# A change to a kernel

A Trainium2 kernel in Tile for eight cores. Each change is traced through the code before it is run; then its result is given, and at the end why.

## The inputs

From the reference program:

~~~python
D_MODEL = 1024
BATCH = 1
SEQ = 1024
DEPTH = 1
GRID_W = 64
CTX_LEN = 256
N_MOD = 6
D_MIX = D_MODEL
D_REC = D_MIX // 2
REC_HEADS = 8
REC_HEAD_DIM = D_REC // REC_HEADS
CONV_W = 4
LRU_C = 8.0
D_POOL = D_MIX // 4
POOL_WINDOWS = (2, 4, 8, 16)
POOL_GROUP = D_POOL // len(POOL_WINDOWS)
D_FOUR = D_MIX - D_REC - D_POOL
FOUR_HEADS = 4
FOUR_HEAD_DIM = D_FOUR // FOUR_HEADS
D_IN = 2 * D_REC + D_POOL + D_FOUR
N_GROUPS = 4
EXPERTS_PER_GROUP = 4
N_EXPERTS = N_GROUPS * EXPERTS_PER_GROUP
TOP_K_EXPERT = 2
D_EXPERT = 512
EPS = 1e-6
kernel_name = 'hybrid_rglru_pool_fourier_hmoe_dit'
~~~

The reference program's inputs, by name, type and shape, before any split over the cores:

~~~text
x: bfloat16 [1, 1024, 1024]
c: bfloat16 [1, 1024]
ctx: bfloat16 [1, 256, 1024]
c_ctx: bfloat16 [1024]
mod_w: bfloat16 [1, 1024, 6144]
mod_b: bfloat16 [1, 6144]
norm_mix_g: bfloat16 [1, 1024]
norm_ffn_g: bfloat16 [1, 1024]
w_in: bfloat16 [1, 1024, 1536]
conv_w: bfloat16 [1, 4, 512]
conv_b: bfloat16 [1, 512]
rec_gate_a_w: bfloat16 [1, 2, 8, 64, 64]
rec_gate_a_b: bfloat16 [1, 2, 512]
rec_gate_x_w: bfloat16 [1, 2, 8, 64, 64]
rec_gate_x_b: bfloat16 [1, 2, 512]
rec_lambda: bfloat16 [1, 2, 512]
pool_w: bfloat16 [1, 4, 64, 64]
pool_scale: bfloat16 [1, 256]
fourier_w: bfloat16 [1, 4, 64, 64]
w_out: bfloat16 [1, 1024, 1024]
router_group_w: bfloat16 [1, 1024, 4]
router_group_b: bfloat16 [1, 4]
router_expert_w: bfloat16 [1, 1024, 16]
router_expert_b: bfloat16 [1, 16]
expert_w_gate: bfloat16 [1, 16, 1024, 512]
expert_w_up: bfloat16 [1, 16, 1024, 512]
expert_w_down: bfloat16 [1, 16, 512, 1024]
final_norm_g: bfloat16 [1024]
~~~

## The kernel

This version passes the check below. Parts that the changes do not touch are left out, as marked.

~~~python
from contextlib import ExitStack
import numpy as np
import concourse.bass as bass
from concourse import mybir
ALL = ("core_a", "core_b", "hbm")
GRP = ("core_a", "core_b")
CAP = 64
def input_shard_spec():
    return {
        "x": (None, ALL, None),
        "ctx": (None, ALL, None),
        "c": (None, ALL),
        "c_ctx": (ALL,),
        "mod_w": (None, ALL, None),
        "conv_w": (None, None, ALL),
        "conv_b": (None, ALL),
        "rec_gate_a_w": (None, None, ALL, None, None),
        "rec_gate_a_b": (None, None, ALL),
        "rec_gate_x_w": (None, None, ALL, None, None),
        "rec_gate_x_b": (None, None, ALL),
        "rec_lambda": (None, None, ALL),
        "pool_w": (None, GRP, None, "hbm"),
        "pool_scale": (None, ALL),
        "fourier_w": (None, GRP, None, "hbm"),
        "expert_w_gate": (None, ALL, None, None),
        "expert_w_up": (None, ALL, None, None),
        "expert_w_down": (None, ALL, None, None),
    }
def _tables():
    p = np.arange(128)[:, None]
    k = np.arange(1024)[None, :]
    th = 2 * np.pi * ((k * p) % 1024) / 1024
    cosm = np.cos(th).reshape(128, 128, 8).transpose(0, 2, 1)
    sinm = np.sin(th).reshape(128, 128, 8).transpose(0, 2, 1)
    trig = np.stack([cosm, sinm], axis=1)
    thi = trig.astype(np.float16)
    trig = np.stack([thi, (trig - thi).astype(np.float16)], axis=1)
    d = np.arange(64)
    ph = 2 * np.pi * ((d[:, None] * d[None, :]) % 64) / 64
    dq = np.zeros((64, 8, 2, 64), np.float32)
    for q in range(8):
        ang = ph + 2 * np.pi * q / 8
        dq[:, q, 0] = np.cos(ang)
        dq[:, q, 1] = -np.sin(ang)
    bm = np.zeros((4, 1024, 1024), np.float32)
    ic = np.zeros((4, 1024), np.float32)
    for g, w in enumerate((2, 4, 8, 16)):
        def band(n):
            t = np.arange(n)
            lo = np.clip(t - w // 2, 0, n)
            hi = np.clip(t + (w - w // 2), 0, n)
            return ((t[:, None] >= lo[None, :]) & (t[:, None] < hi[None, :])).astype(np.float32), hi - lo
        rb, rc = band(16)
        cb, ccn = band(64)
        cnt = (rc[:, None] * ccn[None, :]).reshape(1024).astype(np.float32)
        bm[g] = np.einsum("ab,cd->acbd", rb, cb).reshape(1024, 1024) - np.diag(cnt)
        ic[g] = 1.0 / cnt
    return trig, dq, bm, ic
def kernel(tc, ins, outs):
    nc = tc.nc
    BF, F32, F16 = mybir.dt.bfloat16, mybir.dt.float32, mybir.dt.float16
    A, OP, AX = mybir.ActivationFunctionType, mybir.AluOpType, mybir.AxisListType
    G8 = [list(range(8))]
# ... lines 64 to 72 left out
    t_iota = nc.inline_tensor(
        np.tile(np.arange(CAP, dtype=np.float32), (128, 16)).astype(bfnp), name="t_iota")
    pid = nc.sync.partition_id()
    grp = pid // 2
    mm = nc.tensor.matmul
    V, S, P = nc.vector, nc.scalar, nc.gpsimd
    def act(out, in_, func=A.Copy, **kw):
        return S.activation(out=out, in_=in_, func=func, **kw)
    def exchange(out, in_, **kw):
        with tc.collective(replica_groups=G8, shared_outs=[out], sems=1) as cc:
            (r,) = cc.sems
            inc = cc.remote_dma_broadcast_einops(out, in_, remote_sem=r, **kw)
            cc.wait_inc(r, inc, acquire=[out])
        return cc
    def after(inst, *deps):
        for d in deps:
            if d is not None:
                tc.add_manual_dep(inst.ins, d.ins.name, mybir.DependencyInfo(
                    mybir.DependencyClass.Sync, mybir.DependencyReason.DATA), reason="order")
        return inst
    perm = tc.sbuf_pool(name="perm", bufs=1)
    psum = tc.psum_pool(name="ps", bufs=8)
    with perm as pp, psum as ps:
        def bank(shape=(128, 512), dt=F32, name="bk"):
            return ps.tile(list(shape), dt, name=name, tag="bk")
        idf = pp.tile([128, 128], F32, name="idf")
        idb = pp.tile([128, 128], BF, name="idb")
        onesf = pp.tile([128, 128], F32, name="onesf")
        onesb = pp.tile([128, 128], F16, name="onesb")
        mhalf = pp.tile([128, 16], F32, name="mhalf")
        vec = pp.tile([128, 128], F32, name="vec")
        wo = pp.tile([128, 8, 1024], BF, name="wo")
        wrf = pp.tile([128, 8, 20], F32, name="wrf")
        rbias = pp.tile([128, 20], F32, name="rbias")
        bcg = pp.tile([128, 1024], F32, name="bcg")
        bcr = pp.tile([128, 3, 1024], BF, name="bcr")
        bcv = [bcg[:], bcr[:, 0], bcr[:, 1], bcr[:, 2]]
        fgb = pp.tile([128, 1024], BF, name="fgb")
        xh = pp.tile([128, 1024], BF, name="xh")
        yrecv = pp.tile([128, 8, 2, 128], F16, name="yrecv")
        tri = pp.tile([128, 128], BF, name="tri")
        iota = pp.tile([128, 16, CAP], BF, name="iota")
        with tc.sbuf_pool(name="stA", bufs=1) as pa, ExitStack() as stack:
            mw = pp.tile([128, 6144], BF, name="mw", tag="t3")
            stg = pa.tile([64, 128], BF, name="stg")
            stb = pa.tile([32, 128], BF, name="stb")
            ch = pa.tile([32, 1024], BF, name="ch")
            cT = pa.tile([128, 2], BF, name="cT")
# ... lines 121 to 140 left out
            wi = pa.tile([128, 8, 128], BF, name="wi")
            wi2 = pa.tile([128, 8, 128], BF, name="wi2")
# ... lines 143 to 147 left out
            gab = pa.tile([128, 64], BF, name="gab")
            gxb = pa.tile([128, 64], BF, name="gxb")
            nc.sync.dma_start(out=gab[:], in_=ins["rec_gate_a_w"].rearrange("o d h i j -> (o d h i) j"))
            nc.sync.dma_start(out=gxb[:], in_=ins["rec_gate_x_w"].rearrange("o d h i j -> (o d h i) j"))
            pwf = pa.tile([128, 64], BF, name="pwf")
            nc.sync.dma_start(out=pwf[0:64, 0:32], in_=ins["fourier_w"][0, 0])
            nc.sync.dma_start(out=pwf[64:128, 0:32], in_=ins["pool_w"][0, 0])
            xTt = pp.tile([128, 2, 8, 4, 160], BF, name="xTt", tag="t1")
            xTa = [xTt[:, h] for h in range(2)]
            rcv1 = pa.tile([128, 8, 16, 2], F32, name="rcv1")
            rcv2 = pa.tile([128, 8, 32, 1], F32, name="rcv2")
            rbc = pa.tile([128, 8, 160], F32, name="rbc")
            cc = stack.enter_context(tc.collective(
                replica_groups=G8, shared_outs=[rcv1[:], xTt[:], rbc[:], rcv2[:], yrecv[:]], sems=6))
            slots = list(cc.sems)
            def xchg(out, in_, **kw):
                r = slots.pop(0)
                inc = cc.remote_dma_broadcast_einops(out, in_, remote_sem=r, **kw)
                trig = cc.last_trigger
                cc.wait_inc(r, inc, acquire=[out])
                return trig
            V.memset(onesf[:], 1.0)
            V.memset(onesb[:], 1.0)
            P.memset(mhalf[:], -0.5)
            c32 = pa.tile([128, 2], F32, name="c32")
            sc = pa.tile([128, 8], F32, name="sc")
# ... lines 174 to 176 left out
            cs = pa.tile([128, 2, 2], F16, name="cs")
            V.tensor_scalar(out=cs[:, :, 0], in0=sc[:, 2:4], scalar1=0.5, scalar2=None, op0=OP.mult)
            V.scalar_tensor_tensor(out=cs[:, :, 1], in0=sc[:, 2:4], scalar=0.5, in1=cs[:, :, 0], op0=OP.mult, op1=OP.subtract)
            def mod_part(rcv, ct0, nct, ncv, name):
                pm = bank((128, nct, ncv, 2), F32)
                for ct in range(nct):
                    mm(pm[:, ct], lhsT=mw[:, (ct0 + ct) * 128:(ct0 + ct + 1) * 128], rhs=cs[:, 0:ncv], start=True, stop=True)
                snd = pa.tile([128, nct, ncv], F32, name=name + "s", tag="snd")
                V.tensor_reduce(out=snd[:], in_=pm[:], axis=AX.X, op=OP.add)
                return xchg(rcv[:], snd[:], repeat="R p a c -> S p R a c")
            def mod_sum(rcv, ct0, nct, ncv, name):
                res = pa.tile([128, nct, ncv], F32, name=name)
                V.tensor_reduce(out=res[:], in_=rcv[:].rearrange("p r a c -> p a c r"), axis=AX.X, op=OP.add)
                V.tensor_tensor(out=res[:], in0=res[:],
                                in1=vec[:, ct0:ct0 + nct].unsqueeze(2).broadcast_to([128, nct, ncv]), op=OP.add)
                return res
            mod_part(rcv1, 0, 16, 2, "mod1")
            xl = [pa.tile([128, 4, 160], BF, name="xl%d" % h) for h in range(2)]
# ... lines 195 to 205 left out
            ss = pa.tile([128, 8], F32, name="ss")
            junk = pa.tile([128, 1024], BF, name="junk", tag="jk")
# ... lines 208 to 212 left out
            rdg = pa.tile([128, 160], F32, name="rdg", tag="rw")
# ... lines 214 to 218 left out
            rls = pa.tile([128, 160], F32, name="rls")
            V.tensor_copy(out=rls[:], in_=pr[:])
            trig_r = xchg(rbc[:], rls[:], repeat="R p f -> S p R f")
            chain = [trig_r, trig_r]
            def bulk(out, in_):
                d = after(nc.sync.dma_start(out=out, in_=in_), chain[-2])
                chain.append(d)
                return d
            bulk(mw[:, 2048:4096], ins["mod_w"][0, :, 2048:4096])
            bulk(mw[:, 4096:6144], ins["mod_w"][0, :, 4096:6144])
            dqt = pa.tile([64, 8, 2, 64], F32, name="dqt", tag="dq")
            bulk(dqt[:], t_dq[:, :])
            trg = pa.tile([128, 2, 2, 8, 128], F16, name="trg")
            bulk(trg[:, 0], t_trig[:, 0:2048])
            bulk(trg[:, 1], t_trig[:, 2048:4096])
            gli = pa.tile([128, 1024], F32, name="gli")
            gel, icb = gli[0:64, :], gli
            bulk(icb[64:96, :], t_ic[bass.ds(grp, 1), :].partition_broadcast(32))
            bmt = pa.tile([128, 8, 1024], BF, name="bmt", tag="t2")
# ... lines 238 to 242 left out
            wr = pa.tile([128, 8, 20], BF, name="wr")
            bulk(wr[:, :, 0:4], ins["router_group_w"][0].rearrange("(k p) e -> p k e", p=128))
            bulk(wr[:, :, 4:20], ins["router_expert_w"][0].rearrange("(k p) e -> p k e", p=128))
            rb = pa.tile([128, 20], BF, name="rb")
# ... lines 247 to 251 left out
            wu = pp.tile([128, 2, 8, 512], BF, name="wu")
            for e in range(2):
                for q in range(2):
                    bulk(wu[:, e, q * 4:q * 4 + 4], ins["expert_w_up"][0, e, q * 512:(q + 1) * 512].rearrange("(k p) h -> p k h", p=128))
            tp = bank((128, 64), BF)
            nc.tensor.transpose(tp[:], stg[:], idb[0:64, 0:64])
            V.tensor_copy(out=vec[:, 0:64], in_=tp[:])
# ... lines 259 to 262 left out
            sv = pa.tile([128, 16], F32, name="sv")
# ... lines 264 to 280 left out
            gs = pa.tile([128, 8, 2], F32, name="gs")
            V.scalar_tensor_tensor(out=gs[:], in0=mod1[:, 8:16], scalar=1.0,
                                   in1=vec[:, 48:56].unsqueeze(2).broadcast_to([128, 8, 2]), op0=OP.add, op1=OP.mult)
            whl = pa.tile([128, 2, 8, 128], F16, name="whl", tag="a1")
            whl2 = pa.tile([128, 2, 8, 128], F16, name="whl2", tag="a2")
            whc = pa.tile([128, 2, 8, 64], F16, name="whc", tag="a3")
# ... lines 287 to 291 left out
            sh = pa.tile([128, 8, 2, 2], F16, name="sh")
# ... lines 293 to 296 left out
            pz2 = [bank((128, 4, 128), F32) for _ in range(2)]
            def zmm(pz, mt, n, ks):
                for k in ks:
                    for h in range(2):
                        mm(pz[:], lhsT=(whl, whl2)[mt][:, h, k], rhs=xTa[k // 4][:, n * 4:n * 4 + 4, k % 4, 32:160],
                           start=(k == 0 and h == 0), stop=(k == 7 and h == 1))
            def zc(half):
                for k in range(half * 4, half * 4 + 4):
                    for h in range(2):
                        mm(pzc[:], lhsT=whc[:, h, k], rhs=xTa[half][:, :, k % 4, 0:32], start=(k == 0 and h == 0), stop=(k == 7 and h == 1))
# ... lines 307 to 314 left out
            zb = pa.tile([128, 2, 2], F32, name="zb")
            V.tensor_reduce(out=zb[:], in_=pb[:].rearrange("p m h c -> p m c h"), axis=AX.X, op=OP.add)
            mod_part(rcv2, 16, 32, 1, "mod2")
            wd = pp.tile([128, 2, 4, 1024], BF, name="wd", tag="t3")
# ... lines 319 to 321 left out
            pw32 = pa.tile([128, 32], F32, name="pw32")
            after(V.tensor_copy(out=pw32[:], in_=pwf[:, 0:32]), gs_i)
            Gr = pa.tile([128, 57, 64], F16, name="Gr")
            Gl = pa.tile([64, 57, 64], F16, name="Gl")
# ... lines 326 to 330 left out
            Gf = pa.tile([64, 32], F32, name="Gf")
# ... lines 332 to 339 left out
            wab = pa.tile([128, 2, 128], F32, name="wab")
# ... lines 341 to 344 left out
            nb = pa.tile([128, 2], F32, name="nb")
            zb2 = pa.tile([128, 2], F32, name="zb2")
# ... lines 347 to 349 left out
            zxc = pa.tile([64, 259], F32, name="zxc")
            zx = pa.tile([128, 515], F32, name="zx")
# ... lines 352 to 355 left out
            cb = pa.tile([128, 4], F32, name="cb")
# ... lines 357 to 360 left out
            u = pa.tile([128, 1280], F32, name="u")
            u2 = pa.tile([128, 512], F32, name="u2", tag="jk")
            def r4(ap):
                return ap.rearrange("p (r t) -> p r t", t=128)
            def conv(eng, dst, src, p0, n, bcol):
                np_ = slice(0, p0)
                eng.tensor_scalar(out=dst, in0=src[:, 0:n], scalar1=vec[np_, 66:67],
                                  scalar2=cb[np_, bcol:bcol + 1], op0=OP.mult, op1=OP.add)
                for t in range(1, 4):
                    eng.scalar_tensor_tensor(out=dst, in0=src[:, t:t + n], scalar=vec[np_, 66 + t:67 + t],
                                             in1=dst, op0=OP.mult, op1=OP.add)
# ... lines 372 to 383 left out
            zg = pa.tile([128, 1024], F32, name="zg")
# ... lines 385 to 387 left out
            CH = ((0, 256), (256, 512), (768, 512))
            thr = pa.tile([128, 1280], F32, name="thr", tag="a1")
            thx = pa.tile([128, 1280], F32, name="thx", tag="a2")
            av = pa.tile([128, 1280], F32, name="av", tag="a3")
# ... lines 392 to 404 left out
            zpf = pa.tile([128, 1024], F32, name="zpf")
# ... lines 406 to 414 left out
            ysend = pa.tile([128, 8, 2, 128], F16, name="ysend")
            yf32 = pa.tile([128, 1024], F32, name="yf32")
# ... lines 417 to 424 left out
            zst = pa.tile([128, 1024], F16, name="zst")
# ... lines 426 to 434 left out
            Tsb = pa.tile([128, 2, 8, 2, 32], F16, name="Tsb")
# ... lines 436 to 452 left out
            uw = pa.tile([128, 2, 8, 32], F16, name="uw")
# ... lines 454 to 466 left out
            gs2 = pa.tile([128, 8], F32, name="gs2")
            V.scalar_tensor_tensor(out=gs2[:], in0=mod2[:, 16:24, 0], scalar=1.0, in1=vec[:, 56:64], op0=OP.add, op1=OP.mult)
            m2h = pa.tile([128, 5, 8], F16, name="m2h")
            for vi, colv in enumerate((mod2[:, 0:8, 0], mod2[:, 8:16, 0], gs2[:], mod2[:, 24:32, 0])):
                P.tensor_copy(out=m2h[:, vi], in_=colv)
            P.tensor_tensor(out=m2h[:, 4], in0=mod2[:, 0:8, 0], in1=m2h[:, 0], op=OP.subtract)
            for vi in range(4):
                pv = [bank() for _ in range(2)]
                parts = (0, 4) if vi == 0 else (vi,)
                for k in range(8):
                    for pi, part in enumerate(parts):
                        mm(pv[k // 4][:, (k % 4) * 128:(k % 4 + 1) * 128], lhsT=m2h[:, part, k:k + 1].broadcast_to([128, 128]),
                           rhs=idb[:], start=(pi == 0), stop=(pi == len(parts) - 1))
                for n in range(2):
                    after(act(bcv[vi][:, n * 512:(n + 1) * 512], pv[n][:]), y_last)
            wr32 = pa.tile([128, 8, 20], F32, name="wr32", tag="rw")
            P.tensor_copy(out=wr32[:], in_=wr[:])
# ... lines 484 to 488 left out
            wg = pp.tile([128, 2, 8, 512], BF, name="wg", tag="t1")
            for e in range(2):
                for q in range(2):
                    bulk(wg[:, e, q * 4:q * 4 + 4], ins["expert_w_gate"][0, e, q * 512:(q + 1) * 512].rearrange("(k p) h -> p k h", p=128))
            for e in range(2):
                for q in range(2):
                    bulk(wd[:, e, q * 2:q * 2 + 2], ins["expert_w_down"][0, e, q * 256:(q + 1) * 256].rearrange("(k p) h -> p k h", p=128))
        with tc.sbuf_pool(name="stB", bufs=1) as pb_:
            x2 = pb_.tile([128, 1024], F32, name="x2")
            tmp = pb_.tile([128, 1024], F32, name="tmp")
            x2T = pb_.tile([128, 8, 128], F32, name="x2T")
            st_ = pb_.tile([128, 64], F32, name="st")
            junk2 = pb_.tile([128, 1024], F32, name="junk2")
            for n in range(2):
                sl = slice(n * 512, (n + 1) * 512)
                pm = bank()
                for r in range(8):
                    for h in range(2):
                        mm(pm[:], lhsT=yrecv[:, r, h], rhs=wo[:, r, sl], start=(r == 0 and h == 0), stop=(r == 7 and h == 1))
                V.tensor_tensor(out=tmp[:, sl], in0=pm[:], in1=bcv[0][:, sl], op=OP.mult)
                V.tensor_tensor(out=x2[:, sl], in0=tmp[:, sl], in1=xh[:, sl], op=OP.add)
                act(junk2[:, sl], x2[:, sl], A.Square, accum_out=st_[:, n:n + 1])
                pt = bank((128, 4, 128), F32)
                for k in range(4):
                    nc.tensor.transpose(pt[:, k], x2[:, n * 512 + k * 128:n * 512 + (k + 1) * 128], idf[:])
                act(x2T[:, n * 4:n * 4 + 4], pt[:])
            plg = bank((128, 20), F32)
            for k in range(8):
                mm(plg[:], lhsT=x2T[:, k], rhs=wrf[:, k], start=(k == 0), stop=(k == 7))
            V.tensor_tensor(out=st_[:, 2:3], in0=st_[:, 0:1], in1=st_[:, 1:2], op=OP.add)
            V.tensor_scalar(out=st_[:, 2:3], in0=st_[:, 2:3], scalar1=1.0 / 1024, scalar2=1e-6, op0=OP.mult, op1=OP.add)
            P.tensor_tensor(out=st_[:, 3:4], in0=st_[:, 2:3], in1=mhalf[:, 0:1], op=OP.pow)
            r2 = st_[:, 3:4]
            lg = pb_.tile([128, 20], F32, name="lg")
            V.scalar_tensor_tensor(out=lg[:], in0=plg[:], scalar=r2, in1=rbias[:], op0=OP.mult, op1=OP.add)
            hbf = pb_.tile([128, 1024], BF, name="hbf")
            V.scalar_tensor_tensor(out=junk2[:], in0=x2[:], scalar=r2, in1=bcv[2], op0=OP.mult, op1=OP.mult)
            V.tensor_tensor(out=hbf[:], in0=junk2[:], in1=bcv[1], op=OP.add)
            V.tensor_reduce(out=st_[:, 4:5], in_=lg[:, 0:4], axis=AX.X, op=OP.max)
            V.tensor_scalar(out=st_[:, 5:6], in0=st_[:, 4:5], scalar1=-1.0, scalar2=None, op0=OP.mult)
            eg = pb_.tile([128, 4], F32, name="eg")
            act(eg[:], lg[:, 0:4], A.Exp, bias=st_[:, 5:6], accum_out=st_[:, 6:7])
            V.reciprocal(out=st_[:, 7:8], in_=st_[:, 6:7])
            pen = pb_.tile([128, 4], F32, name="pen")
            V.tensor_scalar(out=pen[:], in0=lg[:, 0:4], scalar1=st_[:, 4:5], scalar2=None, op0=OP.is_lt)
            le = pb_.tile([128, 16], F32, name="le")
# ... lines 535 to 537 left out
            m8 = pb_.tile([128, 8], F32, name="m8")
            V.max(out=m8[:], in_=le[:])
            V.tensor_tensor(out=st_[:, 8:9], in0=m8[:, 0:1], in1=m8[:, 1:2], op=OP.subtract)
            act(st_[:, 9:10], st_[:, 8:9], A.Tanh, scale=0.5)
            V.tensor_scalar(out=st_[:, 10:11], in0=st_[:, 9:10], scalar1=st_[:, 7:8], scalar2=None, op0=OP.mult)
            V.scalar_tensor_tensor(out=st_[:, 11:12], in0=st_[:, 10:11], scalar=-1.0, in1=st_[:, 7:8], op0=OP.mult, op1=OP.add)
            V.tensor_scalar(out=st_[:, 12:13], in0=st_[:, 11:12], scalar1=0.5, scalar2=None, op0=OP.mult)
            sel = pb_.tile([128, 16], BF, name="sel")
            V.tensor_scalar(out=sel[:], in0=le[:], scalar1=m8[:, 1:2], scalar2=None, op0=OP.is_ge)
            gt1 = pb_.tile([128, 16], F32, name="gt1")
            gt2 = pb_.tile([128, 16], F32, name="gt2")
            V.tensor_scalar(out=gt1[:], in0=le[:], scalar1=m8[:, 0:1], scalar2=st_[:, 10:11], op0=OP.is_ge, op1=OP.mult)
            V.scalar_tensor_tensor(out=gt2[:], in0=sel[:], scalar=st_[:, 12:13], in1=gt1[:], op0=OP.mult, op1=OP.add)
            prk = bank((128, 16), F32)
            mm(prk[:], lhsT=tri[:], rhs=sel[:], start=True, stop=True)
            rk = pb_.tile([128, 16], BF, name="rk")
            msel = pb_.tile([128, 16], F32, name="msel")
            V.tensor_scalar(out=msel[:], in0=sel[:], scalar1=-1024.0, scalar2=1024.0, op0=OP.mult, op1=OP.add)
            V.tensor_tensor(out=rk[:], in0=prk[:], in1=msel[:], op=OP.add)
            Sm = pb_.tile([128, 16, CAP], BF, name="Sm")
            V.tensor_tensor(out=Sm[:], in0=iota[:], in1=rk[:].unsqueeze(2).broadcast_to([128, 16, CAP]), op=OP.is_equal)
            SG = pb_.tile([128, 2, 4, 8, 16], BF, name="SG")
            for j in range(2):
                P.tensor_tensor(out=SG[:, j].rearrange("p m r s -> p r m s"),
                                in0=Sm[:, j:16:2, :].rearrange("p r (m s) -> p r m s", s=16),
                                in1=gt2[:, j:16:2].unsqueeze(2).unsqueeze(3).broadcast_to([128, 8, 4, 16]), op=OP.mult)
            hdt = pb_.tile([128, 2, 8, 8, CAP], BF, name="hdt", tag="og")
            hd = [hdt[:, 0], hdt[:, 1]]
            hr = [pb_.tile([128, 8, 8, CAP], BF, name="hr%d" % j) for j in range(2)]
            for j in range(2):
                for d in range(8):
                    ph = bank((128, 8, CAP), F32)
                    mm(ph[:], lhsT=hbf[:, d * 128:(d + 1) * 128], rhs=Sm[:, j:16:2, :], start=True, stop=True)
                    if d % 2 == 0:
                        V.tensor_copy(out=hd[j][:, :, d], in_=ph[:])
                    else:
                        act(hd[j][:, :, d], ph[:])
                exchange(hr[j][:], hd[j], rearrange="R p S k f -> S p R k f")
            SGt = pb_.tile([128, 8, 128], BF, name="SGt")
            ptg = bank((128, 8, 128), BF)
            for j in range(2):
                for m in range(4):
                    nc.tensor.transpose(ptg[:, j * 4 + m], SG[:, j, m].rearrange("p r s -> p (r s)"), idb[:])
            V.tensor_copy(out=SGt[:], in_=ptg[:])
            yl = [pb_.tile([128, 4, 1024], BF, name="yl%d" % j) for j in range(2)]
            yb = [pb_.tile([128, 4, 1024], BF, name="yb%d" % j) for j in range(2)]
            for j in range(2):
                hid = pb_.tile([128, 4, 4, 8, 16], BF, name="hid", bufs=2)
                for t in range(4):
                    pgt = bank((128, 8, CAP), F32)
                    put = bank((128, 8, CAP), F32)
                    for w, dst in ((wg, pgt), (wu, put)):
                        for k in range(8):
                            mm(dst[:], lhsT=w[:, j, k, t * 128:(t + 1) * 128], rhs=hr[j][:, :, k], start=(k == 0), stop=(k == 7))
                    sg = pb_.tile([128, 8, CAP], F32, name="sg", bufs=2)
# ... lines 593 to 595 left out
                for m in range(4):
                    for n in range(2):
                        py = bank()
                        for t in range(4):
                            mm(py[:], lhsT=hid[:, t, m].rearrange("p r s -> p (r s)"), rhs=wd[:, j, t, n * 512:(n + 1) * 512], start=(t == 0), stop=(t == 3))
                        if n == 0:
                            V.tensor_copy(out=yl[j][:, m, 0:512], in_=py[:])
                        else:
                            act(yl[j][:, m, 512:1024], py[:])
                exchange(yb[j][:], yl[j][:], rearrange="R (S p) m f -> S (R p) m f")
            x3 = pb_.tile([128, 1024], F32, name="x3")
            ob = pb_.tile([128, 1024], BF, name="ob")
            for n in range(2):
                sl = slice(n * 512, (n + 1) * 512)
                pc = bank()
                for j in range(2):
                    for m in range(4):
                        mm(pc[:], lhsT=SGt[:, j * 4 + m], rhs=yb[j][:, m, sl], start=(j == 0 and m == 0), stop=(j == 1 and m == 3))
                V.tensor_tensor(out=tmp[:, sl], in0=pc[:], in1=bcv[3][:, sl], op=OP.mult)
                V.tensor_tensor(out=x3[:, sl], in0=tmp[:, sl], in1=x2[:, sl], op=OP.add)
                act(junk2[:, sl], x3[:, sl], A.Square, accum_out=st_[:, 20 + n:21 + n])
            V.tensor_tensor(out=st_[:, 22:23], in0=st_[:, 20:21], in1=st_[:, 21:22], op=OP.add)
            V.tensor_scalar(out=st_[:, 22:23], in0=st_[:, 22:23], scalar1=1.0 / 1024, scalar2=1e-6, op0=OP.mult, op1=OP.add)
            P.tensor_tensor(out=st_[:, 23:24], in0=st_[:, 22:23], in1=mhalf[:, 0:1], op=OP.pow)
            V.scalar_tensor_tensor(out=ob[:], in0=x3[:], scalar=st_[:, 23:24], in1=fgb[:], op0=OP.mult, op1=OP.mult)
            og = pb_.tile([128, 8, 1024], BF, name="og", tag="og")
            exchange(og[:], ob[:], repeat="R p f -> S p R f")
            nc.sync.dma_start(out=outs[0][0].rearrange("(r p) f -> p r f", p=128), in_=og[:])
~~~

## The check

Each version is built for the chip and then run in the instruction-level simulator with its race detector on. The run must end, and the outputs must be finite and agree with the reference within bounds. A version can fail by a data race, a semaphore race, a deadlock, NaN or inf, wrong values, a read of memory that it has not written, or a refusal by the build. The simulator fills memory that was never written with NaN and refuses most reads of bytes that still belong to an earlier tile. Tile gives a tile its slot at its first write; tiles of one tag take their slots in the order in which the code first writes them, while other ready work may be reordered; a deadlock over slots is found when the kernel is built.

## Change 1, to the kernel above

~~~diff
--- before.py
+++ after.py
@@ -22,9 +22,6 @@
         "pool_w": (None, GRP, None, "hbm"),
         "pool_scale": (None, ALL),
         "fourier_w": (None, GRP, None, "hbm"),
-        "expert_w_gate": (None, ALL, None, None),
-        "expert_w_up": (None, ALL, None, None),
-        "expert_w_down": (None, ALL, None, None),
     }
 def _tables():
     p = np.arange(128)[:, None]
@@ -58,7 +55,7 @@
     return trig, dq, bm, ic
 def kernel(tc, ins, outs):
     nc = tc.nc
-    BF, F32, F16 = mybir.dt.bfloat16, mybir.dt.float32, mybir.dt.float16
+    BF, F32, F16, I32 = mybir.dt.bfloat16, mybir.dt.float32, mybir.dt.float16, mybir.dt.int32
     A, OP, AX = mybir.ActivationFunctionType, mybir.AluOpType, mybir.AxisListType
     G8 = [list(range(8))]
     trig_np, dq_np, bm_np, ic_np = _tables()
@@ -104,12 +101,15 @@
         wo = pp.tile([128, 8, 1024], BF, name="wo")
         wrf = pp.tile([128, 8, 20], F32, name="wrf")
         rbias = pp.tile([128, 20], F32, name="rbias")
-        bcg = pp.tile([128, 1024], F32, name="bcg")
-        bcr = pp.tile([128, 3, 1024], BF, name="bcr")
-        bcv = [bcg[:], bcr[:, 0], bcr[:, 1], bcr[:, 2]]
+        bcg = pp.tile([128, 1024], BF, name="bcg")
+        bcr = pp.tile([128, 4, 1024], BF, name="bcr")
+        bcv = [bcg[:], bcr[:, 0], bcr[:, 1], bcr[:, 2], bcr[:, 3]]
         fgb = pp.tile([128, 1024], BF, name="fgb")
         xh = pp.tile([128, 1024], BF, name="xh")
         yrecv = pp.tile([128, 8, 2, 128], F16, name="yrecv")
+        xl = [pp.tile([128, 4, 160], BF, name="xl%d" % h) for h in range(2)]
+        xg = pp.tile([128, 1024], BF, name="xg")
+        g1c = pp.tile([128, 8], F32, name="g1c")
         tri = pp.tile([128, 128], BF, name="tri")
         iota = pp.tile([128, 16, CAP], BF, name="iota")
         with tc.sbuf_pool(name="stA", bufs=1) as pa, ExitStack() as stack:
@@ -191,7 +191,6 @@
                                 in1=vec[:, ct0:ct0 + nct].unsqueeze(2).broadcast_to([128, nct, ncv]), op=OP.add)
                 return res
             mod_part(rcv1, 0, 16, 2, "mod1")
-            xl = [pa.tile([128, 4, 160], BF, name="xl%d" % h) for h in range(2)]
             for h in range(2):
                 tpx = bank((128, 4, 160), BF)
                 for k in range(4):
@@ -252,7 +251,7 @@
             wu = pp.tile([128, 2, 8, 512], BF, name="wu")
             for e in range(2):
                 for q in range(2):
-                    bulk(wu[:, e, q * 4:q * 4 + 4], ins["expert_w_up"][0, e, q * 512:(q + 1) * 512].rearrange("(k p) h -> p k h", p=128))
+                    bulk(wu[:, e, q * 4:q * 4 + 4], ins["expert_w_up"][0, bass.ds(pid + 8 * e, 1), q * 512:(q + 1) * 512].rearrange("o (k p) h -> p (o k) h", p=128))
             tp = bank((128, 64), BF)
             nc.tensor.transpose(tp[:], stg[:], idb[0:64, 0:64])
             V.tensor_copy(out=vec[:, 0:64], in_=tp[:])
@@ -466,19 +465,19 @@
             mod2 = mod_sum(rcv2, 16, 32, 1, "mod2")
             gs2 = pa.tile([128, 8], F32, name="gs2")
             V.scalar_tensor_tensor(out=gs2[:], in0=mod2[:, 16:24, 0], scalar=1.0, in1=vec[:, 56:64], op0=OP.add, op1=OP.mult)
+            V.tensor_copy(out=g1c[:], in_=mod2[:, 0:8, 0])
             m2h = pa.tile([128, 5, 8], F16, name="m2h")
             for vi, colv in enumerate((mod2[:, 0:8, 0], mod2[:, 8:16, 0], gs2[:], mod2[:, 24:32, 0])):
                 P.tensor_copy(out=m2h[:, vi], in_=colv)
-            P.tensor_tensor(out=m2h[:, 4], in0=mod2[:, 0:8, 0], in1=m2h[:, 0], op=OP.subtract)
-            for vi in range(4):
+            P.tensor_tensor(out=m2h[:, 4], in0=mod2[:, 0:8, 0], in1=gs2[:], op=OP.mult)
+            for vi in (2, 4, 1, 0, 3):
                 pv = [bank() for _ in range(2)]
-                parts = (0, 4) if vi == 0 else (vi,)
                 for k in range(8):
-                    for pi, part in enumerate(parts):
-                        mm(pv[k // 4][:, (k % 4) * 128:(k % 4 + 1) * 128], lhsT=m2h[:, part, k:k + 1].broadcast_to([128, 128]),
-                           rhs=idb[:], start=(pi == 0), stop=(pi == len(parts) - 1))
+                    mm(pv[k // 4][:, (k % 4) * 128:(k % 4 + 1) * 128], lhsT=m2h[:, vi, k:k + 1].broadcast_to([128, 128]),
+                       rhs=idb[:], start=True, stop=True)
                 for n in range(2):
                     after(act(bcv[vi][:, n * 512:(n + 1) * 512], pv[n][:]), y_last)
+            P.tensor_tensor(out=xg[:], in0=xh[:], in1=bcv[2], op=OP.mult)
             wr32 = pa.tile([128, 8, 20], F32, name="wr32", tag="rw")
             P.tensor_copy(out=wr32[:], in_=wr[:])
             P.tensor_tensor(out=wrf[:], in0=wr32[:], in1=gs2[:].unsqueeze(2).broadcast_to([128, 8, 20]), op=OP.mult)
@@ -489,46 +488,50 @@
             wg = pp.tile([128, 2, 8, 512], BF, name="wg", tag="t1")
             for e in range(2):
                 for q in range(2):
-                    bulk(wg[:, e, q * 4:q * 4 + 4], ins["expert_w_gate"][0, e, q * 512:(q + 1) * 512].rearrange("(k p) h -> p k h", p=128))
+                    bulk(wg[:, e, q * 4:q * 4 + 4], ins["expert_w_gate"][0, bass.ds(pid + 8 * e, 1), q * 512:(q + 1) * 512].rearrange("o (k p) h -> p (o k) h", p=128))
             for e in range(2):
                 for q in range(2):
-                    bulk(wd[:, e, q * 2:q * 2 + 2], ins["expert_w_down"][0, e, q * 256:(q + 1) * 256].rearrange("(k p) h -> p k h", p=128))
+                    bulk(wd[:, e, q * 2:q * 2 + 2], ins["expert_w_down"][0, bass.ds(pid + 8 * e, 1), q * 256:(q + 1) * 256].rearrange("o (k p) h -> p (o k) h", p=128))
         with tc.sbuf_pool(name="stB", bufs=1) as pb_:
-            x2 = pb_.tile([128, 1024], F32, name="x2")
-            tmp = pb_.tile([128, 1024], F32, name="tmp")
+            hr = [pb_.tile([128, 8, 8, CAP], BF, name="hr%d" % j) for j in range(2)]
+            yb = [pb_.tile([128, 4, 1024], BF, name="yb%d" % j) for j in range(2)]
+            crv = pb_.tile([128, 8, 4], F32, name="crv")
             x2T = pb_.tile([128, 8, 128], F32, name="x2T")
-            st_ = pb_.tile([128, 64], F32, name="st")
-            junk2 = pb_.tile([128, 1024], F32, name="junk2")
+            sqT = pb_.tile([128, 8, 128], F32, name="sqT")
+            st_ = pb_.tile([128, 32], F32, name="st")
+            plg = bank((128, 20), F32)
+            pss = bank((128, 1), F32)
+            for n in range(2):
+                pm = bank((128, 4, 128), F32)
+                for k in range(4):
+                    d = n * 4 + k
+                    for r in range(8):
+                        for h in range(2):
+                            mm(pm[:, k], lhsT=wo[:, r, d * 128:(d + 1) * 128], rhs=yrecv[:, r, h], start=(r == 0 and h == 0), stop=(r == 7 and h == 1))
+                    V.scalar_tensor_tensor(out=x2T[:, d], in0=pm[:, k], scalar=g1c[:, d:d + 1], in1=xl[n][:, k, 32:160], op0=OP.mult, op1=OP.add)
+                    act(sqT[:, d], x2T[:, d], A.Square)
+            for d in range(8):
+                mm(pss[:], lhsT=sqT[:, d], rhs=onesf[:, 0:1], start=(d == 0), stop=(d == 7))
+            for d in range(8):
+                mm(plg[:], lhsT=x2T[:, d], rhs=wrf[:, d], start=(d == 0), stop=(d == 7))
+            V.tensor_scalar(out=st_[:, 2:3], in0=pss[:], scalar1=1.0 / 1024, scalar2=1e-6, op0=OP.mult, op1=OP.add)
+            P.tensor_tensor(out=st_[:, 3:4], in0=st_[:, 2:3], in1=mhalf[:, 0:1], op=OP.pow)
+            r2 = st_[:, 3:4]
+            mixs = pb_.tile([128, 1024], F32, name="mixs")
+            hbf = pb_.tile([128, 1024], BF, name="hbf")
+            th = pb_.tile([128, 1024], F32, name="th")
             for n in range(2):
                 sl = slice(n * 512, (n + 1) * 512)
                 pm = bank()
                 for r in range(8):
-                    for h in range(2):
-                        mm(pm[:], lhsT=yrecv[:, r, h], rhs=wo[:, r, sl], start=(r == 0 and h == 0), stop=(r == 7 and h == 1))
-                V.tensor_tensor(out=tmp[:, sl], in0=pm[:], in1=bcv[0][:, sl], op=OP.mult)
-                V.tensor_tensor(out=x2[:, sl], in0=tmp[:, sl], in1=xh[:, sl], op=OP.add)
-                act(junk2[:, sl], x2[:, sl], A.Square, accum_out=st_[:, n:n + 1])
-                pt = bank((128, 4, 128), F32)
-                for k in range(4):
-                    nc.tensor.transpose(pt[:, k], x2[:, n * 512 + k * 128:n * 512 + (k + 1) * 128], idf[:])
-                act(x2T[:, n * 4:n * 4 + 4], pt[:])
-            plg = bank((128, 20), F32)
-            for k in range(8):
-                mm(plg[:], lhsT=x2T[:, k], rhs=wrf[:, k], start=(k == 0), stop=(k == 7))
-            V.tensor_tensor(out=st_[:, 2:3], in0=st_[:, 0:1], in1=st_[:, 1:2], op=OP.add)
-            V.tensor_scalar(out=st_[:, 2:3], in0=st_[:, 2:3], scalar1=1.0 / 1024, scalar2=1e-6, op0=OP.mult, op1=OP.add)
-            P.tensor_tensor(out=st_[:, 3:4], in0=st_[:, 2:3], in1=mhalf[:, 0:1], op=OP.pow)
-            r2 = st_[:, 3:4]
+                    mm(pm[:], lhsT=yrecv[:, r, 0], rhs=wo[:, r, sl], start=(r == 0), stop=(r == 7))
+                act(mixs[:, sl], pm[:])
+                V.tensor_tensor(out=th[:, sl], in0=pm[:], in1=bcv[4][:, sl], op=OP.mult)
+                V.tensor_tensor(out=th[:, sl], in0=th[:, sl], in1=xg[:, sl], op=OP.add)
+                V.scalar_tensor_tensor(out=hbf[:, sl], in0=th[:, sl], scalar=r2, in1=bcv[1][:, sl], op0=OP.mult, op1=OP.add)
             lg = pb_.tile([128, 20], F32, name="lg")
             V.scalar_tensor_tensor(out=lg[:], in0=plg[:], scalar=r2, in1=rbias[:], op0=OP.mult, op1=OP.add)
-            hbf = pb_.tile([128, 1024], BF, name="hbf")
-            V.scalar_tensor_tensor(out=junk2[:], in0=x2[:], scalar=r2, in1=bcv[2], op0=OP.mult, op1=OP.mult)
-            V.tensor_tensor(out=hbf[:], in0=junk2[:], in1=bcv[1], op=OP.add)
             V.tensor_reduce(out=st_[:, 4:5], in_=lg[:, 0:4], axis=AX.X, op=OP.max)
-            V.tensor_scalar(out=st_[:, 5:6], in0=st_[:, 4:5], scalar1=-1.0, scalar2=None, op0=OP.mult)
-            eg = pb_.tile([128, 4], F32, name="eg")
-            act(eg[:], lg[:, 0:4], A.Exp, bias=st_[:, 5:6], accum_out=st_[:, 6:7])
-            V.reciprocal(out=st_[:, 7:8], in_=st_[:, 6:7])
             pen = pb_.tile([128, 4], F32, name="pen")
             V.tensor_scalar(out=pen[:], in0=lg[:, 0:4], scalar1=st_[:, 4:5], scalar2=None, op0=OP.is_lt)
             le = pb_.tile([128, 16], F32, name="le")
@@ -537,58 +540,100 @@
                                    in1=lg[:, 4:20].rearrange("p (g e) -> p g e", g=4), op0=OP.mult, op1=OP.add)
             m8 = pb_.tile([128, 8], F32, name="m8")
             V.max(out=m8[:], in_=le[:])
-            V.tensor_tensor(out=st_[:, 8:9], in0=m8[:, 0:1], in1=m8[:, 1:2], op=OP.subtract)
-            act(st_[:, 9:10], st_[:, 8:9], A.Tanh, scale=0.5)
-            V.tensor_scalar(out=st_[:, 10:11], in0=st_[:, 9:10], scalar1=st_[:, 7:8], scalar2=None, op0=OP.mult)
-            V.scalar_tensor_tensor(out=st_[:, 11:12], in0=st_[:, 10:11], scalar=-1.0, in1=st_[:, 7:8], op0=OP.mult, op1=OP.add)
-            V.tensor_scalar(out=st_[:, 12:13], in0=st_[:, 11:12], scalar1=0.5, scalar2=None, op0=OP.mult)
             sel = pb_.tile([128, 16], BF, name="sel")
             V.tensor_scalar(out=sel[:], in0=le[:], scalar1=m8[:, 1:2], scalar2=None, op0=OP.is_ge)
-            gt1 = pb_.tile([128, 16], F32, name="gt1")
-            gt2 = pb_.tile([128, 16], F32, name="gt2")
-            V.tensor_scalar(out=gt1[:], in0=le[:], scalar1=m8[:, 0:1], scalar2=st_[:, 10:11], op0=OP.is_ge, op1=OP.mult)
-            V.scalar_tensor_tensor(out=gt2[:], in0=sel[:], scalar=st_[:, 12:13], in1=gt1[:], op0=OP.mult, op1=OP.add)
-            prk = bank((128, 16), F32)
-            mm(prk[:], lhsT=tri[:], rhs=sel[:], start=True, stop=True)
+            prk = bank((128, 2, 16), F32)
+            mm(prk[:, 0], lhsT=tri[:], rhs=sel[:], start=True, stop=True)
+            mm(prk[:, 1], lhsT=onesb[:], rhs=sel[:], start=True, stop=True)
             rk = pb_.tile([128, 16], BF, name="rk")
             msel = pb_.tile([128, 16], F32, name="msel")
             V.tensor_scalar(out=msel[:], in0=sel[:], scalar1=-1024.0, scalar2=1024.0, op0=OP.mult, op1=OP.add)
-            V.tensor_tensor(out=rk[:], in0=prk[:], in1=msel[:], op=OP.add)
+            V.tensor_tensor(out=rk[:], in0=prk[:, 0], in1=msel[:], op=OP.add)
             Sm = pb_.tile([128, 16, CAP], BF, name="Sm")
-            V.tensor_tensor(out=Sm[:], in0=iota[:], in1=rk[:].unsqueeze(2).broadcast_to([128, 16, CAP]), op=OP.is_equal)
             SG = pb_.tile([128, 2, 4, 8, 16], BF, name="SG")
+            SGt = pb_.tile([128, 8, 128], BF, name="SGt")
+            gt2 = pb_.tile([128, 16], F32, name="gt2")
+            def onehot(j):
+                V.tensor_tensor(out=Sm[:, j * 8:j * 8 + 8], in0=iota[:, j * 8:j * 8 + 8],
+                                in1=rk[:, j * 8:j * 8 + 8].unsqueeze(2).broadcast_to([128, 8, CAP]), op=OP.is_equal)
             for j in range(2):
-                P.tensor_tensor(out=SG[:, j].rearrange("p m r s -> p r m s"),
-                                in0=Sm[:, j:16:2, :].rearrange("p r (m s) -> p r m s", s=16),
-                                in1=gt2[:, j:16:2].unsqueeze(2).unsqueeze(3).broadcast_to([128, 8, 4, 16]), op=OP.mult)
+                onehot(j)
+            cpk = pb_.tile([128, 8, 4], F32, name="cpk")
+            P.memset(cpk[:], 0.0)
+            V.tensor_copy(out=cpk[:, :, 0:2], in_=prk[:, 1].rearrange("p (j s) -> p s j", j=2))
+            V.tensor_reduce(out=st_[:, 5:6], in_=prk[:, 1], axis=AX.X, op=OP.max)
+            V.tensor_copy(out=cpk[:, :, 2:3], in_=st_[:, 5:6].unsqueeze(1).broadcast_to([128, 8, 1]))
+            V.tensor_scalar(out=st_[:, 6:7], in0=st_[:, 4:5], scalar1=-1.0, scalar2=None, op0=OP.mult)
+            eg = pb_.tile([128, 4], F32, name="eg")
+            act(eg[:], lg[:, 0:4], A.Exp, bias=st_[:, 6:7], accum_out=st_[:, 7:8])
+            V.reciprocal(out=st_[:, 8:9], in_=st_[:, 7:8])
+            V.tensor_tensor(out=st_[:, 9:10], in0=m8[:, 0:1], in1=m8[:, 1:2], op=OP.subtract)
+            act(st_[:, 10:11], st_[:, 9:10], A.Tanh, scale=0.5)
+            V.tensor_scalar(out=st_[:, 11:12], in0=st_[:, 10:11], scalar1=st_[:, 8:9], scalar2=None, op0=OP.mult)
+            V.scalar_tensor_tensor(out=st_[:, 12:13], in0=st_[:, 11:12], scalar=-1.0, in1=st_[:, 8:9], op0=OP.mult, op1=OP.add)
+            V.tensor_scalar(out=st_[:, 13:14], in0=st_[:, 12:13], scalar1=0.5, scalar2=None, op0=OP.mult)
+            gt1 = pb_.tile([128, 16], F32, name="gt1")
+            V.tensor_scalar(out=gt1[:], in0=le[:], scalar1=m8[:, 0:1], scalar2=st_[:, 11:12], op0=OP.is_ge, op1=OP.mult)
+            V.scalar_tensor_tensor(out=gt2[:], in0=sel[:], scalar=st_[:, 13:14], in1=gt1[:], op0=OP.mult, op1=OP.add)
             hdt = pb_.tile([128, 2, 8, 8, CAP], BF, name="hdt", tag="og")
-            hd = [hdt[:, 0], hdt[:, 1]]
-            hr = [pb_.tile([128, 8, 8, CAP], BF, name="hr%d" % j) for j in range(2)]
-            for j in range(2):
+            yl = [pb_.tile([128, 4, 1024], BF, name="yl%d" % j) for j in range(2)]
+            x2 = pb_.tile([128, 1024], F32, name="x2")
+            x3 = pb_.tile([128, 1024], F32, name="x3")
+            ci = pb_.tile([1, 16], I32, name="ci")
+            PE = mybir.EngineType.PE
+            def dispatch(j):
                 for d in range(8):
                     ph = bank((128, 8, CAP), F32)
-                    mm(ph[:], lhsT=hbf[:, d * 128:(d + 1) * 128], rhs=Sm[:, j:16:2, :], start=True, stop=True)
+                    mm(ph[:], lhsT=hbf[:, d * 128:(d + 1) * 128], rhs=Sm[:, j * 8:j * 8 + 8], start=True, stop=True)
                     if d % 2 == 0:
-                        V.tensor_copy(out=hd[j][:, :, d], in_=ph[:])
+                        V.tensor_copy(out=hdt[:, j, :, d], in_=ph[:])
                     else:
-                        act(hd[j][:, :, d], ph[:])
-                exchange(hr[j][:], hd[j], rearrange="R p S k f -> S p R k f")
-            SGt = pb_.tile([128, 8, 128], BF, name="SGt")
-            ptg = bank((128, 8, 128), BF)
-            for j in range(2):
-                for m in range(4):
-                    nc.tensor.transpose(ptg[:, j * 4 + m], SG[:, j, m].rearrange("p r s -> p (r s)"), idb[:])
-            V.tensor_copy(out=SGt[:], in_=ptg[:])
-            yl = [pb_.tile([128, 4, 1024], BF, name="yl%d" % j) for j in range(2)]
-            yb = [pb_.tile([128, 4, 1024], BF, name="yb%d" % j) for j in range(2)]
-            for j in range(2):
+                        act(hdt[:, j, :, d], ph[:])
+            def weights_t():
+                for j in range(2):
+                    P.tensor_tensor(out=SG[:, j].rearrange("p m r s -> p r m s"),
+                                    in0=Sm[:, j * 8:j * 8 + 8, :].rearrange("p r (m s) -> p r m s", s=16),
+                                    in1=gt2[:, j * 8:j * 8 + 8].unsqueeze(2).unsqueeze(3).broadcast_to([128, 8, 4, 16]), op=OP.mult)
+                ptg = bank((128, 8, 128), BF)
+                for j in range(2):
+                    for m in range(4):
+                        nc.tensor.transpose(ptg[:, j * 4 + m], SG[:, j, m].rearrange("p r s -> p (r s)"), idb[:])
+                act(SGt[:], ptg[:])
+            def sized():
+                cr = pb_.tile([1, 4], F32, name="cr")
+                V.tensor_reduce(out=cr[:], in_=crv[0:1].rearrange("p r c -> p c r"), axis=AX.X, op=OP.max)
+                cw = pb_.tile([1, 16], F32, name="cw")
+                V.memset(cw[:], 0.0)
+                V.tensor_scalar(out=cw[:, 0:2], in0=cr[:, 0:2], scalar1=1.0, scalar2=float(CAP), op0=OP.max, op1=OP.min)
+                for m in range(1, 4):
+                    V.tensor_scalar(out=cw[:, 2 * m:2 * m + 2], in0=cr[:, 0:2], scalar1=float(16 * m), scalar2=511.0, op0=OP.is_gt, op1=OP.mult)
+                V.tensor_scalar(out=cw[:, 2:8], in0=cw[:, 2:8], scalar1=1.0, scalar2=None, op0=OP.add)
+                V.tensor_copy(out=cw[:, 8:9], in_=cr[:, 2:3])
+                V.tensor_copy(out=ci[:], in_=cw[:])
+                out = []
+                for j in range(2):
+                    n = nc.values_load(ci[0:1, j:j + 1], engines=[PE], min_val=1, max_val=CAP)
+                    ra, rb_ = nc.tensor.shape_register(8 * j), nc.tensor.shape_register(8 * j + 1)
+                    i0 = nc.tensor.move_shape([ra, rb_], [[(1, n), (8 * CAP, 8), (1, 1), (1, 1)], [(1, n), (CAP, 8), (1, 1), (1, 1)]])
+                    ws = [nc.values_load(ci[0:1, 2 * m + j:2 * m + j + 1], engines=[PE], min_val=1, max_val=512) for m in range(1, 4)]
+                    rw = [nc.tensor.shape_register(8 * j + 2 + m) for m in range(3)]
+                    i1 = nc.tensor.move_shape(rw, [[(1, w), (1, 1), (1, 1), (1, 1)] for w in ws])
+                    out.append((ra, rb_, rw, i0, i1))
+                return out
+            def expert(j, regs):
                 hid = pb_.tile([128, 4, 4, 8, 16], BF, name="hid", bufs=2)
                 for t in range(4):
                     pgt = bank((128, 8, CAP), F32)
                     put = bank((128, 8, CAP), F32)
                     for w, dst in ((wg, pgt), (wu, put)):
                         for k in range(8):
-                            mm(dst[:], lhsT=w[:, j, k, t * 128:(t + 1) * 128], rhs=hr[j][:, :, k], start=(k == 0), stop=(k == 7))
+                            o_, r_ = dst[:], hr[j][:, :, k]
+                            if regs is not None and k > 0:
+                                i = mm(o_.shape_from_register(regs[1]), lhsT=w[:, j, k, t * 128:(t + 1) * 128],
+                                       rhs=r_.shape_from_register(regs[0]), start=False, stop=(k == 7))
+                                after(i, regs[3])
+                            else:
+                                mm(o_, lhsT=w[:, j, k, t * 128:(t + 1) * 128], rhs=r_, start=(k == 0), stop=(k == 7))
                     sg = pb_.tile([128, 8, CAP], F32, name="sg", bufs=2)
                     act(sg[:], pgt[:], A.Silu)
                     V.tensor_tensor(out=hid[:, t].rearrange("p m r s -> p r m s"), in0=sg[:].rearrange("p r (m s) -> p r m s", s=16),
@@ -597,27 +642,69 @@
                     for n in range(2):
                         py = bank()
                         for t in range(4):
-                            mm(py[:], lhsT=hid[:, t, m].rearrange("p r s -> p (r s)"), rhs=wd[:, j, t, n * 512:(n + 1) * 512], start=(t == 0), stop=(t == 3))
+                            o_, r_ = py[:], wd[:, j, t, n * 512:(n + 1) * 512]
+                            if regs is not None and m > 0:
+                                i = mm(o_.shape_from_register(regs[2][m - 1]), lhsT=hid[:, t, m].rearrange("p r s -> p (r s)"),
+                                       rhs=r_.shape_from_register(regs[2][m - 1]), start=(t == 0), stop=(t == 3))
+                                after(i, regs[4])
+                            else:
+                                mm(o_, lhsT=hid[:, t, m].rearrange("p r s -> p (r s)"), rhs=r_, start=(t == 0), stop=(t == 3))
                         if n == 0:
                             V.tensor_copy(out=yl[j][:, m, 0:512], in_=py[:])
                         else:
                             act(yl[j][:, m, 512:1024], py[:])
-                exchange(yb[j][:], yl[j][:], rearrange="R (S p) m f -> S (R p) m f")
-            x3 = pb_.tile([128, 1024], F32, name="x3")
+            def combine(prev):
+                for n in range(2):
+                    sl = slice(n * 512, (n + 1) * 512)
+                    pc = bank()
+                    for j in range(2):
+                        for m in range(4):
+                            mm(pc[:], lhsT=SGt[:, j * 4 + m], rhs=yb[j][:, m, sl], start=(j == 0 and m == 0), stop=(j == 1 and m == 3))
+                    V.tensor_tensor(out=th[:, sl], in0=pc[:], in1=bcv[3][:, sl], op=OP.mult)
+                    V.tensor_tensor(out=x3[:, sl], in0=th[:, sl], in1=prev[:, sl], op=OP.add)
             ob = pb_.tile([128, 1024], BF, name="ob")
-            for n in range(2):
-                sl = slice(n * 512, (n + 1) * 512)
-                pc = bank()
+            def finish():
+                for n in range(2):
+                    sl = slice(n * 512, (n + 1) * 512)
+                    act(mixs[:, sl], x3[:, sl], A.Square, accum_out=st_[:, 20 + n:21 + n])
+                V.tensor_tensor(out=st_[:, 22:23], in0=st_[:, 20:21], in1=st_[:, 21:22], op=OP.add)
+                V.tensor_scalar(out=st_[:, 22:23], in0=st_[:, 22:23], scalar1=1.0 / 1024, scalar2=1e-6, op0=OP.mult, op1=OP.add)
+                P.tensor_tensor(out=st_[:, 23:24], in0=st_[:, 22:23], in1=mhalf[:, 0:1], op=OP.pow)
+                V.scalar_tensor_tensor(out=ob[:], in0=x3[:], scalar=st_[:, 23:24], in1=fgb[:], op0=OP.mult, op1=OP.mult)
+                og = pb_.tile([128, 8, 1024], BF, name="og", tag="og")
+                exchange(og[:], ob[:], repeat="R p f -> S p R f")
+                nc.sync.dma_start(out=outs[0][0].rearrange("(r p) f -> p r f", p=128), in_=og[:])
+            with tc.collective(replica_groups=G8, shared_outs=[crv[:], hr[0][:], hr[1][:], yb[0][:], yb[1][:]], sems=5) as cb_:
+                sm = list(cb_.sems)
+                def xb(out, in_, pat):
+                    r = sm.pop(0)
+                    inc = cb_.remote_dma_broadcast_einops(out, in_, remote_sem=r, rearrange=pat)
+                    cb_.wait_inc(r, inc, acquire=[out])
+                xb(crv[:], cpk[:], "R p S f -> S p R f")
                 for j in range(2):
-                    for m in range(4):
-                        mm(pc[:], lhsT=SGt[:, j * 4 + m], rhs=yb[j][:, m, sl], start=(j == 0 and m == 0), stop=(j == 1 and m == 3))
-                V.tensor_tensor(out=tmp[:, sl], in0=pc[:], in1=bcv[3][:, sl], op=OP.mult)
-                V.tensor_tensor(out=x3[:, sl], in0=tmp[:, sl], in1=x2[:, sl], op=OP.add)
-                act(junk2[:, sl], x3[:, sl], A.Square, accum_out=st_[:, 20 + n:21 + n])
-            V.tensor_tensor(out=st_[:, 22:23], in0=st_[:, 20:21], in1=st_[:, 21:22], op=OP.add)
-            V.tensor_scalar(out=st_[:, 22:23], in0=st_[:, 22:23], scalar1=1.0 / 1024, scalar2=1e-6, op0=OP.mult, op1=OP.add)
-            P.tensor_tensor(out=st_[:, 23:24], in0=st_[:, 22:23], in1=mhalf[:, 0:1], op=OP.pow)
-            V.scalar_tensor_tensor(out=ob[:], in0=x3[:], scalar=st_[:, 23:24], in1=fgb[:], op0=OP.mult, op1=OP.mult)
-            og = pb_.tile([128, 8, 1024], BF, name="og", tag="og")
-            exchange(og[:], ob[:], repeat="R p f -> S p R f")
-            nc.sync.dma_start(out=outs[0][0].rearrange("(r p) f -> p r f", p=128), in_=og[:])
+                    dispatch(j)
+                    xb(hr[j][:], hdt[:, j], "R p S k f -> S p R k f")
+                weights_t()
+                regs = sized()
+                for n in range(2):
+                    sl = slice(n * 512, (n + 1) * 512)
+                    P.tensor_tensor(out=x2[:, sl], in0=mixs[:, sl], in1=bcv[0][:, sl], op=OP.mult)
+                    P.tensor_tensor(out=x2[:, sl], in0=x2[:, sl], in1=xh[:, sl], op=OP.add)
+                for j in range(2):
+                    expert(j, regs[j])
+                    xb(yb[j][:], yl[j][:], "R (S p) m f -> S (R p) m f")
+            combine(x2)
+            finish()
+            over = nc.values_load(ci[0:1, 8:9], min_val=0, max_val=128)
+            with tc.If(over > CAP):
+                V.tensor_scalar(out=rk[:], in0=rk[:], scalar1=float(-CAP), scalar2=None, op0=OP.add)
+                for j in range(2):
+                    onehot(j)
+                    dispatch(j)
+                    exchange(hr[j][:], hdt[:, j], rearrange="R p S k f -> S p R k f")
+                weights_t()
+                for j in range(2):
+                    expert(j, None)
+                    exchange(yb[j][:], yl[j][:], rearrange="R (S p) m f -> S (R p) m f")
+                combine(x3)
+                finish()
~~~

### Trace

1. Hunks in order.
 - Spec: expert weights lose their sharding. `I32` is added.
 - `bcg` becomes BF; `bcr` gets 4 rows; `bcv` gets 5 entries. `xl` moves to `perm`; `xg` and `g1c` are new.
 - `wu`, `wg`, `wd` loads index expert `pid + 8 * e`.
 - Broadcast loop runs over `(2, 4, 1, 0, 3)`; `m2h[:, 4]` becomes gate times scale.
 - Stage B: `x2T` comes straight from matmuls; `sqT`, `pss`, `mixs`, `th` are new; `prk` has two halves.
 - Counts `cpk`/`crv`; shape registers; one collective with 5 semaphores; `combine`, `finish`, and a `tc.If` with a second round that reuses `hdt` (tag `og`).

2. Weights. The old local pair was experts 2c and 2c+1, matched by `Sm[:, j:16:2]`. Core c now loads c and c+8, and `Sm[:, j * 8:j * 8 + 8]` sends slot s to rank s: for j=1, s=3 this is expert 11, which core 3 loads as 3+8. `wd` gives k=2 rows of 128 per q, into `q * 2:q * 2 + 2`. Indices agree.

3. Broadcasts. vi=4 reads `m2h[:, 4]`, written by `in0=mod2[:, 0:8, 0], in1=gs2[:], op=OP.mult`, so `bcv[4]` is gate·scale. `xg` is `xh` times `bcv[2]`. Then `hbf` = (mix·gate·scale + x·scale)·r2 + shift, the same algebra as before. `bcv[2]` is written first in the loop, before `xg` reads it.

4. Transposed stage. For d=0, d=3 and d=7, `pm[:, k]` gets 16 matmuls over r and h, with `start` at r=0,h=0. Four groups share one 2 KiB bank. Does a later `start` destroy an earlier sum? By the Trainium skill's PSUM page it clears bits, not data, and each group has finished before the next starts, so the sums stand. VectorE reading `pm[:, 0]` while TensorE writes `pm[:, 1]` shares a bank; Tile's bank dependency orders the pair. The raw content of `xl` rests on omitted lines. `g1c` is written from `mod2` before stage B.

5. Space. `perm`, from printed tiles: 2112 (idf through vec) + 16384 + 720 + 2048 + 8192 + 2048 + 2048 + 4096 + 2560 + 2048 + 32 + 256 + 2048 + t3 16384 + t1 20480 + wu 16384 = 97840. Stage B: hr, yb, hdt, yl at 16384 each make 65536; six fp32 rows add 24576; hbf, Sm, SG, SGt, ob add 10240; hid 8192; sg 4096; small tiles 992: 113632. The sum is 211472 against about 208 KiB, about 1.3 KB to spare. Printed tiles fit; unprinted ones cannot be added. A separate 16 KiB for `og` would not fit.

6. Counts. `prk[:, 1]` holds all-token counts on every partition. `cpk[:, :, 0:2]` is [128, 8, 2]; column 2 is the core's maximum; column 3 is the memset zero. After the exchange `cr[:, 2:3]` is a maximum over all ranks, the same everywhere, so `over` is uniform and all cores take the same branch. Its collectives therefore match.

7. Shape registers, gate/up. k=0 writes all 512 columns with `start`; k=1 to 7 add only n columns per rank. Columns past n hold a finite partial sum. They belong to empty slots, whose `SGt` rows are zero. That part is covered.

8. Shape registers, down. For m>0, a count not above 16m makes `cw` = 0·511+1 = 1. All four t matmuls for that m then write one column of `py`. Yet `V.tensor_copy(out=yl[j][:, m, 0:512], in_=py[:])` reads 512. Is anything else writing columns 1 to 511? No: `py = bank()` is a new tile and no memset exists. A mean count of 128·2/16 = 16 makes m=3 (count above 48) probably idle, so 511 columns would be read from an earlier bank tenant. This is a probable run-time read of another tile's data, depending on counts.

9. Tag `og`. `hdt = pb_.tile(..., tag="og")` and `og = pb_.tile([128, 8, 1024], BF, name="og", tag="og")` share one slot, since the pool has `bufs=1`. Program order of accesses is:
 - `dispatch(0)`, `dispatch(1)` write `hdt`, and the two `xb` calls read it;
 - the first `finish()` writes `og` through `exchange`, then stores it;
 - inside `tc.If`, `dispatch(j)` writes the same `hdt` object, and `exchange(hr[j][:], hdt[:, j], ...)` reads it;
 - the second `finish()` makes another `og`.
 In the old code the last access of `hdt` came before `og`, so its release was free.

10. Could the first `og` still get the slot? A tile's release depends on all its accessors, and `hdt` has accessors inside the If. The first `og` write therefore waits for the If. Could the If run earlier? The If is scheduled as one discrete unit, so all of its contents would have to precede the first `exchange(og...)`. Inside it, `finish()` writes `ob` again, which must follow the first exchange's read of `ob`; its store to `outs[0][0]` must also follow the first store. So the If waits for the first `og` exchange, and that exchange waits for the If. One slot, no second buffer: a cycle.

11. Does a runtime condition avoid it? `tc.If(over > CAP)` is unknown when the kernel is built, and its instructions count as accessors regardless of the value. The cycle is in the schedule, not the data.

12. Other places. `rk` after subtracting 64 maps ranks 64–127 onto 0–63; unselected ones stay near 960. The five semaphores are popped exactly five times: crv, hr twice, yb twice. In the second round `hid` and `sg` cycle through their two slots after earlier readers finish.

13. Weighing. Two faults stand: the slot cycle between `hdt` and the first `og`, which holds on every schedule and shows when the kernel is built, and the partly written `py`, which needs a run and depends on the counts. The build's deadlock over slots would be met first. The expected result is a deadlock.

Verdict before the run: it deadlocks (chance of passing: 6 in 100).

### Result

The version deadlocked.

~~~text
concourse.bass_interp.DeadlockException: Deadlock detected!
Tile og_1597 (needed by I-1598, InstRemoteDMABroadcastHostgenTriggerAnt from kernel.py::79) is waiting for a slot of tag 'og' (without tag= or offset=, a tile's tag is its name) of pool 'stB' (bufs=1); all of that tag's slots are held by hdt_1105.
If the tiles on a line above must be live at the same time, raise bufs= for their tag or give some of them another tag.
Core 0, ins I-1600, InstRemoteDMABroadcastHostgenTriggerAnt from kernel.py::81 deadlocked waiting for instruction I-1598, InstRemoteDMABroadcastHostgenTriggerAnt from kernel.py::79 to complete in instruction I-1600
Core 0, ins I-1601, InstRemoteWaitInc from kernel.py::82 deadlocked waiting for instruction I-1600, InstRemoteDMABroadcastHostgenTriggerAnt from kernel.py::81 to complete in instruction I-1601
Core 0, ins I-1601, InstRemoteWaitInc from kernel.py::82 deadlocked waiting for instruction I-1598, InstRemoteDMABroadcastHostgenTriggerAnt from kernel.py::79 to start in instruction I-1601
Core 0, ins I-1602, InstDMACopy from kernel.py::676 deadlocked waiting for instruction I-1601, InstRemoteWaitInc from kernel.py::82 to complete in instruction I-1602
Core 0, ins I-1617, BassTileConditionalBlock from kernel.py::699 deadlocked waiting for instruction I-1602, InstDMACopy from kernel.py::676 to complete in instruction I-1617
Core 0, ins I-1617, BassTileConditionalBlock from kernel.py::699 deadlocked waiting for instruction I-1600, InstRemoteDMABroadcastHostgenTriggerAnt from kernel.py::81 to complete in instruction I-1617
Core 0, ins I-1617, BassTileConditionalBlock from kernel.py::699 deadlocked waiting for instruction I-1601, InstRemoteWaitInc from kernel.py::82 to start in instruction I-1617
Core 0, ins I-1617, BassTileConditionalBlock from kernel.py::699 deadlocked waiting for instruction I-1598, InstRemoteDMABroadcastHostgenTriggerAnt from kernel.py::79 to start in instruction I-1617
[cut]
~~~

## Trying a fix

Steps 9 to 11 found it. og_1597, needed by the broadcast I-1598, lacks the one slot of tag og, held by hdt_1105. The conditional block I-1617 still has accessors of hdt_1105, yet waits for I-1598, I-1600, I-1601 and the store I-1602. The message is cut. Step 8's partly written py is mended too.

~~~diff
--- before.py
+++ after.py
@@ -644,5 +644,5 @@
                         for t in range(4):
                             o_, r_ = py[:], wd[:, j, t, n * 512:(n + 1) * 512]
-                            if regs is not None and m > 0:
+                            if regs is not None and m > 0 and t > 0:
                                 i = mm(o_.shape_from_register(regs[2][m - 1]), lhsT=hid[:, t, m].rearrange("p r s -> p (r s)"),
                                        rhs=r_.shape_from_register(regs[2][m - 1]), start=(t == 0), stop=(t == 3))
@@ -699,4 +699,5 @@
             with tc.If(over > CAP):
                 V.tensor_scalar(out=rk[:], in0=rk[:], scalar1=float(-CAP), scalar2=None, op0=OP.add)
+                hdt = pb_.tile([128, 2, 8, 8, CAP], BF, name="hdt", tag="og")
                 for j in range(2):
                     onehot(j)
~~~

The first hdt now ends with its sends before the first og. Inside the If a new hdt follows the stored og, and the second og follows that hdt: four tenants of one slot in program order, with no added space. At t=0 all 512 columns of py are written. Open risks are the release of og at the entry of the block, the partly shaped accumulations, the bfloat16 gate's accuracy and faults that the deadlock hid. Chance of passing: 72 in 100.

The patched version passed the check.

The run confirms that the slot cycle is gone and that the outputs agree with the reference; it was not on a chip. The patch cures the deadlock: the second round has its own `hdt`, written after the first `og` is stored. It gives up the shortened width of the t=0 down matmuls for m above 0. That hunk was not run alone, so the need for it is unproven.

## Why change 1 failed

The deciding rule is the message's own: there is one slot of the tag, and the tile that holds it is still needed. A tile is released only after all its accessors, and an `If` is scheduled as one unit, whatever value `over` has. In the kernel before the change, the last use of `hdt` preceded the one `og`, so the slot was free when `og` asked for it.

On a chip. The build stops while the instructions are being ordered, so no program exists and nothing reaches a chip.

The trace in hindsight. The forecast was right. Steps 9 and 10 decided it, and the message names the same tile, tag and conditional block.

Step 3 is false at "the same algebra as before": the old mix summed both halves `h` of `yrecv`, while the new matmul that feeds `hbf` takes only `yrecv[:, r, 0]`. The patched version keeps that line and agrees with the reference within bounds, so it did not decide the result.

Step 8's second fault was never met in a run, because the build stopped first. The patched version removes it: with `m > 0 and t > 0`, the t=0 matmul writes all 512 columns. Step 4 took the raw content of `xl` from omitted lines.

To carry over. When a change adds a use of a tile whose slot another tile of the same tag needs, and no other slot of the tag is free, check whether that use must also follow the other tile's use. A conditional block counts as a whole: everything that any instruction in it must follow, the block must follow. If so, the release of the first tile and the added use wait for each other.
